# A change to a kernel

A Trainium2 kernel in raw Bass. Each change is traced through the code before it is run; then its result is given, and at the end why.

## The inputs

From the reference program:

~~~python
D_MODEL = 1024
BATCH = 1
SEQ = 256
DEPTH = 2
N_EVEN = (DEPTH + 1) // 2
N_ODD = DEPTH // 2
NORM_EPS = 1e-6
HEAD_DIM = 64
ROPE_DIM = HEAD_DIM // 4
ROPE_THETA = 500000.0
MASK_NEG = -1e30
RWKV_HEADS = 8
RWKV_WIDTH = RWKV_HEADS * HEAD_DIM
RWKV_DECAY_RANK = 32
RWKV_A_RANK = 32
RWKV_GATE_RANK = 96
RWKV_GN_EPS = 64e-5
RWKV_COLS = 3 * RWKV_WIDTH + RWKV_DECAY_RANK + RWKV_A_RANK + RWKV_GATE_RANK
RWKV_SPLITS = [RWKV_WIDTH, 2 * RWKV_WIDTH, 3 * RWKV_WIDTH, 3 * RWKV_WIDTH + RWKV_DECAY_RANK, 3 * RWKV_WIDTH + RWKV_DECAY_RANK + RWKV_A_RANK]
NSA_Q_HEADS = 8
NSA_KV_HEADS = 2
NSA_GROUP = NSA_Q_HEADS // NSA_KV_HEADS
NSA_WIDTH = NSA_Q_HEADS * HEAD_DIM
NSA_KV_WIDTH = NSA_KV_HEADS * HEAD_DIM
NSA_COLS = NSA_WIDTH + 6 * NSA_KV_WIDTH + 3 * NSA_Q_HEADS
NSA_SPLITS = [NSA_WIDTH + i * NSA_KV_WIDTH for i in range(7)]
CMP_BLOCK = 32
CMP_STRIDE = 16
CMP_HIDDEN = 2 * HEAD_DIM
SLC_BLOCK = 64
SLC_TOPN = 16
SLC_Q_CHUNK = 64
WINDOW = 512
WIN_BLOCK = 128
~~~

The reference program's inputs, by name, type and shape:

~~~text
x: float32 [1, 256, 1024]
norm_mix: float32 [2, 1024]
norm_ffn: float32 [2, 1024]
norm_final: float32 [1024]
hyb_w_in: float32 [1, 1024, 3000]
hyb_w_out: float32 [1, 1024, 1024]
rwkv_mu: float32 [1, 1696]
rwkv_w0: float32 [1, 512]
rwkv_w_up: float32 [1, 32, 512]
rwkv_a0: float32 [1, 512]
rwkv_a_up: float32 [1, 32, 512]
rwkv_g_up: float32 [1, 96, 512]
rwkv_k_k: float32 [1, 512]
rwkv_k_a: float32 [1, 512]
rwkv_r_k: float32 [1, 8, 64]
rwkv_gn_w: float32 [1, 512]
rwkv_gn_b: float32 [1, 512]
nsa_pe_k: float32 [1, 32, 64]
nsa_w1_k: float32 [1, 2048, 128]
nsa_b1_k: float32 [1, 128]
nsa_w2_k: float32 [1, 128, 64]
nsa_pe_v: float32 [1, 32, 64]
nsa_w1_v: float32 [1, 2048, 128]
nsa_b1_v: float32 [1, 128]
nsa_w2_v: float32 [1, 128, 64]
ssm_w_in: float32 [1, 1024, 5152]
ssm_conv_w: float32 [1, 4, 3072]
ssm_conv_b: float32 [1, 3072]
ssm_dt_bias: float32 [1, 32]
ssm_a_log: float32 [1, 32]
ssm_d: float32 [1, 32]
ssm_norm_w: float32 [1, 2048]
ssm_w_out: float32 [1, 2048, 1024]
moe_wg: float32 [2, 1024, 4]
moe_bg: float32 [2, 4]
moe_we: float32 [2, 1024, 32]
moe_be: float32 [2, 32]
moe_w_gate: float32 [2, 32, 1024, 512]
moe_w_up: float32 [2, 32, 1024, 512]
moe_w_down: float32 [2, 32, 512, 1024]
~~~

## The kernel

This version passes the check below. Parts that the changes do not touch are left out, as marked.

~~~python
import math
import numpy as np
import concourse.bass as bass
from concourse import mybir
from contextlib import ExitStack
F32 = mybir.dt.float32
F32R = mybir.dt.float32r
U32 = mybir.dt.uint32
I32 = mybir.dt.int32
ALU = mybir.AluOpType
ACT = mybir.ActivationFunctionType
AX = mybir.AxisListType
P = 128
D = 1024
SEQ = 256
HALVES = SEQ // P
KD = D // P
BANK = 512
NEG = -1e30
HEADS, HD = 8, 64
RW = HEADS * HD
W_RANK, A_RANK, G_RANK = 32, 32, 96
RWKV_COLS = 3 * RW + W_RANK + A_RANK + G_RANK
KV = 2
GQ = HEADS // KV
# ... lines 26 to 29 left out
NCMP, CBLK, CSTR = 15, 32, 16
# ... lines 31 to 33 left out
GROUPS = 4
# ... lines 35 to 39 left out
CAP, CAP_S = 64, 32
# ... lines 41 to 44 left out
FIXED = -(-NSLOT // CHUNKS)
BIG = 10
OVER = FIXED + 16
OVER_RING = 2
FIRST_KEY = 16384.0
def columns(spec):
    at, out = 0, {}
    for name, n in spec:
        out[name] = (at, n)
# ... lines 54 to 66 stand in the diff
                       ("ssm_d", DI // P), ("ssm_norm", DI // P),
                       ("rb0", 1), ("rb1", 1)])
ROWS, NROWS = columns([("mix0", D), ("ffn0", D), ("mix1", D), ("ffn1", D), ("final", D), ("gn_w", RW),
                       ("gn_b", RW), ("dt_bias", MH), ("a_log", MH)])
def shape_tables():
    c = np.zeros((P, NCONST), np.float32)
    def put(name, v):
        at, n = CONST[name]
        c[:, at:at + n] = v.reshape(P, n)
    i = np.arange(P)
    put("ident", np.eye(P))
    put("before", (i[:, None] < i[None, :]).astype(np.float32))
    put("upto", (i[:, None] <= i[None, :]).astype(np.float32))
    put("ones", np.ones((P, P)))
    head = np.arange(HEADS)
    put("headones", (i[:, None] // HD == np.arange(2)[None, :]).astype(np.float32))
    put("headsum", np.stack([head[None, :] == 2 * m + i[:, None] // HD for m in range(4)], 1).astype(np.float32))
    spread = np.zeros((P, 4, P), np.float32)
    for m in range(4):
        spread[:HEADS, m, :] = head[:, None] == 2 * m + i[None, :] // HD
    put("headspread", spread)
    loc, pos = i[:, None] % CHK, np.arange(CHK)
    put("ident64", (loc == pos[None, :]).astype(np.float32))
    put("strict_upto", np.concatenate([loc < pos[None, :], loc <= pos[None, :]], 1).astype(np.float32))
    put("slots", np.tile(np.arange(P) % CAP, (P, 1)))
    put("slots_s", np.tile(np.arange(P) % CAP_S, (P, 1)))
    e = np.arange(EXPERTS)
    put("key", np.tile(np.maximum(FIXED - e, 0) * FIRST_KEY - e, (P, 1)))
    put("scankeep", np.tile((np.arange(SEQ) % CHK != 0), (P, 1)))
    put("causal", np.concatenate([np.zeros((P, P)), np.where(i[None, :] <= i[:, None], 0, NEG)], 1))
    tok = i[:, None] + P * np.arange(HALVES)[None, :]
    end = np.arange(NCMP) * CSTR + CBLK - 1
    put("cmpok", (end[None, None, :] <= tok[:, :, None]).astype(np.float32))
    inv = np.power(np.float32(500000.0), -np.arange(ROPE_HALF, dtype=np.float32) * np.float32(2.0 / 16))
    ang = tok[:, :, None].astype(np.float32) * inv
    put("cos", np.cos(ang)), put("sin", np.sin(ang))
    cang = np.zeros((P, ROPE_HALF), np.float32)
    cang[:NCMP] = end[:, None].astype(np.float32) * inv
    put("ccos", np.cos(cang)), put("csin", np.sin(cang))
# ... lines 106 to 111 stand in the diff
    def __init__(self, key, new):
        self.key, self.n, self.new = key, 0, new
    def one(self, mark=None):
        self.n += 1
        if mark is not None:
            assert mark not in self.new, mark
            self.new[mark] = (self.key, self.n)
        return 1
def build(nc, a, known, new):
    ctx = ExitStack()
    sem = lambda name: ctx.enter_context(nc.semaphore(name))
    pe_done, act_done, dve_done, pool_done = sem("pe_done"), sem("act_done"), sem("dve_done"), sem("pool_done")
    sems = {"pe": pe_done, "act": act_done, "dve": dve_done, "pool": pool_done}
    E = {k: Count(k, new) for k in sems}
    PE, AC, DV, PO = E["pe"], E["act"], E["dve"], E["pool"]
    def at(*mark):
        who, n = known.get(mark, ("pe", 1))
        return sems[who], n
# ... lines 130 to 132 left out
    bank = [ctx.enter_context(nc.psum_tensor(f"bank{i}", [P, BANK], F32)) for i in range(4)]
# ... lines 134 to 137 left out
    def C(name, rows=P):
        o, n = CONST[name]
        return cst[0:rows, o:o + n] if o < SHARED else cst_hyb[0:rows, o - SHARED:o - SHARED + n]
    def FT(name, rows=P):
        o, n = FEAT[name]
        return feat[0:rows, o:o + n]
    def row_src(name):
        o, n = ROWS[name]
        return a["rows"][0:1, o:o + n].to_broadcast([P, n])
    turn = {"n": {}, "at": {}, "last": [None] * 8}
    def take(pe, *job, pool=tuple(range(8))):
        n = turn["n"].get(pool, 0)
        turn["n"][pool] = n + 1
        b = pool[n % len(pool)]
        if turn["last"][b] is not None:
            pe.wait_ge(*at("read", *turn["last"][b]))
        turn["last"][b] = job
        new[("bank",) + job] = ("pe", b)
        return bank[b]
    def bank_of(*job):
        return bank[known.get(("bank",) + job, ("pe", 0))[1]]
# ... lines 159 to 172 left out
    def norm_act(act, tag, junk, ss, std):
        from_sums = tag in ("mix1", "final")
        for t in (1, 0) if from_sums else (0, 1):
# ... lines 176 to 181 left out
            nc.scalar.activation(std[:, t:t + 1], ss[:, t:t + 1], ACT.Sqrt, scale=1.0 / D, bias=eps_n[:, 0:1]).then_inc(
                act_done, AC.one(("std", tag, t)))
    def norm_dve(dve, tag, std, rstd, hg, turns=True):
# ... lines 185 to 194 left out
        for t in range(HALVES):
# ... lines 196 to 200 left out
            if turns:
                nc.vector.tensor_scalar(diag[:, t, :], C("ident"), rstd[:, t:t + 1], None, ALU.mult).then_inc(
# ... lines 203 to 215 left out
    def turn_act(act, tag, dst, tiles):
        for t in range(HALVES):
            for q in range(tiles // 4):
                act.wait_ge(*at("turn", tag, t, q))
                nc.scalar.copy(dst[:, 4 * q:4 * q + 4, t * P:(t + 1) * P],
                               bank_of("turn", tag, t, q)[:, :].rearrange("p (k t) -> p k t", k=4)).then_inc(
                    act_done, AC.one(("read", "turn", tag, t, q)))
    s_ld = {n: sem("ld_" + n) for n in ("x", "small", "gain", "w0", "w1", "w2", "par", "nsaw", "wj", "out", "rw", "ident")}
# ... lines 224 to 248 left out
    ux = Area(AREA)("ux", [P, HALVES, KD, P])
# ... lines 250 to 253 left out
    hg_, uT_ = hg_("hg", [P, HALVES, D]), uT_("uT", [P, KD, SEQ])
# ... lines 255 to 272 left out
    wdt = Area(moe.at)("wdt", [P, KD, MH])
    sel = moe("sel", [P, HALVES, 2, CAP])
    gain = Area(moe.at + 4 * 2 * KD * CAP_S)("gain", [P, D])
    xg = moe("xg", [P, 2, KD, CAP])
    selw = moe("selw", [P, HALVES, 2, P])
    selT = moe("selT", [P, 2, SEQ])
    rw = Area(moe.at)("rw", [P, KD, LW])
# ... lines 280 to 303 left out
    def chunk_at(n):
        s, i = divmod(n, CHUNKS)
# ... lines 306 to 321 left out
    def main_piece(layer, s, c):
        n = unit_of(s, c)
        landed, count = LANDED[layer, n]
        return n % NSLOT, raw_main[landed], count
    hyb = Area(AREA)
    R4 = lambda name: hyb(name, [P, 4, SEQ])
    nsac = hyb("nsac", [P, HALVES, 4 * HD])
    zlo, lo3 = hyb("zlo", [P, 2, SEQ + 1]), hyb("lo3", [P, 2, SEQ])
# ... lines 330 to 336 stand in the diff
    par = hyb("par", [P, 4 * RW])
    hyb_fed = int((hyb.at - 2 * 4 * RW - AREA) // SLOT_BYTES)
    rn = hyb("rn", [HEADS, SEQ])
    rkw = hyb("rkw", [P, 4, 2])
    qT = hyb("qT", [P, 4, SEQ])
    kT = hyb("kT", [P, 2, KV, SEQ])
    cmpv = hyb("cmpv", [NCMP, KV, HD])
    kcT = hyb("kcT", [P, KV, NCMP])
    cpen = hyb("cpen", [P, HALVES, NCMP])
    pc = hyb("pc", [P, 2, HALVES, 4, NCMP])
# ... lines 347 to 365 left out
    gate = hyb("gate", [P, HALVES, RW])
    uT = hyb("uT", [P, KD, SEQ])
    qk = hyb("qk", [P, HALVES, 2 * HEADS, HD])
    bon = hyb("bon", [P, HALVES, HEADS])
    st8 = hyb("st8", [P, HALVES, HEADS])
    hyb_half = hyb.slots()
    mixr = hyb("mixr", [P, HALVES, RW])
# ... lines 373 to 378 stand in the diff
    w1 = front[:, :].rearrange("p (l m) -> p l m", m=P)
    ar = front[:, 0:2 * D].rearrange("p (c x s) -> p c x s", c=4, x=2)
    vt = front[:, 2 * D:3 * D].rearrange("p (t d) -> p t d", t=HALVES)
    kt = front[:, 3 * D:4 * D].rearrange("p (t d) -> p t d", t=HALVES)
    pre = flat(uT[:, 0:4, :], "k", "t").rearrange("p (t d) -> p t d", t=HALVES)
    SL = HALVES * HEADS
    ring_ = flat(wr[:, :, :, :], "g", "k", "n")
# ... lines 386 to 396 left out
    S = dd[:, :, :].rearrange("p j (c s) -> p j c s", c=4)
# ... lines 398 to 402 left out
    pcT = flat(mixr[0:NCMP, :, :], "t", "d").rearrange("p (n s) -> p n s", s=P)
# ... lines 404 to 414 left out
    UNITS = [(t, br, g) for t in range(HALVES) for br in range(2) for g in range(KV)]
# ... lines 416 to 419 left out
    at64 = lambda q: slice(CHK * q, CHK * q + CHK)
    head = lambda e, c: slice((2 * c + e) * HD, (2 * c + e + 1) * HD)
    chunk = lambda t, q: slice(t * P + CHK * q, t * P + CHK * (q + 1))
    tok = lambda t: slice(t * P, (t + 1) * P)
    with nc.Block(name="hyb", no_gpsimd_drain=True) as block:
        @block.sync
        def _(sp):
# ... lines 427 to 445 left out
            for x, n in enumerate("kv"):
                load(sp, "nsaw", w1[HD * x:HD * x + HD, :, :], a["nsa_w1_" + n][0].rearrange("(l d) m -> d l m", d=HD))
# ... lines 448 to 466 left out
        def _(dve):
# ... lines 468 to 473 left out
            def shifted(g, j):
# ... lines 475 to 478 left out
                for c in (c0, c0 + 1):
                    go(V.scalar_tensor_tensor(out=zz[:, c, :], in0=zz[:, c, :], scalar=FT("mu")[:, c:c + 1],
                                              in1=z[:, c, 1:SEQ + 1], op0=ALU.mult, op1=ALU.add), "zz", c)
            def shifted_lo(i, n, mu):
                dve.wait_ge(*at("read", "lo", i))
                did(V.tensor_tensor(lo3[0:n, i, :], zlo[0:n, i, 0:SEQ], zlo[0:n, i, 1:SEQ + 1], ALU.subtract))
                go(V.scalar_tensor_tensor(out=lo3[0:n, i, :], in0=lo3[0:n, i, :], scalar=FT(mu, n),
# ... lines 486 to 493 left out
            def scores(i):
# ... lines 495 to 498 left out
                mask = C("causal")[:, P:2 * P] if t == 0 else C("causal")
# ... lines 500 to 521 left out
            def compressed_turned(t):
                if t:
                    dve.wait_ge(*at("oc", 0))
                for e in range(2):
                    dve.wait_ge(*at("pcT", t, e))
                    go(V.tensor_copy(pcT[:, 4 * e:4 * e + 4, :],
                                     bank_of("pcT", t, e)[0:NCMP, :].rearrange("p (n s) -> p n s", n=4)),
                       "read", "pcT", t, e)
            def compressed_out(t):
                dve.wait_ge(*at("oc", t))
                did(V.tensor_tensor(otmp[:, :].rearrange("p (n i) -> p n i", i=HD),
                                    bank_of("oc", t)[:, :].rearrange("p (n i) -> p n i", i=HD),
                                    rep(gv[:, t, :, 0], HD, 2), ALU.mult), "read", "oc", t)
                did(V.tensor_tensor(mixn[:, t, :], mixn[:, t, :], otmp[:, :], ALU.add), "cmpout", t)
            nc.vector.memset(eps_n[:, 0:1], 1e-6)
            nc.vector.memset(eps_n[:, 1:2], GN_EPS)
# ... lines 538 to 543 stand in the diff
            norm_dve(dve, "mix0", std, rstd, u)
            dve.wait_ge(s_ld["small"], 48)
            ok = C("cmpok").rearrange("p (t n) -> p t n", t=HALVES)
            go(V.tensor_scalar(cpen[:, :, :], ok, 1.0, 1e30, ALU.subtract, ALU.mult))
            did(V.tensor_tensor(rkw[:, :, :], rep(C("headones"), 4), rep(FT("r_k"), 2, 2), ALU.mult), "rkw")
            dve.wait_ge(*at("read", "nsa", 1, 1))
            trig = [rep(C(n).rearrange("p (t d) -> p t d", t=HALVES), 2 * HEADS, 2) for n in ("cos", "sin")]
            rope(qk[:, :, :, :], *trig,
# ... lines 552 to 554 left out
            for g in range(KV):
                for half in range(2):
                    go(V.tensor_tensor(blk[:, 16 * half:16 * half + 16, g * NCMP:(g + 1) * NCMP],
                                       cT[:, g, 16 * half:16 * half + 16 * NCMP].rearrange("d (n b) -> d b n", b=16),
                                       rep(pe_[:, 16 * half:16 * half + 16], NCMP, 2), ALU.add), "blk", g, half)
# ... lines 560 to 562 left out
            for x in range(2):
                dve.wait_ge(*at("hsg", x))
                go(V.tensor_tensor(hid[:, x, :], hid[:, x, :], hsg[:, x, :], ALU.mult), "hid", x)
            shifted(NK, 1)
            dve.wait_ge(dve_done, DV.n)
            go(V.tensor_tensor(kk[:, :, :], k4, rep(FT("k_k"), SEQ, 2), ALU.mult))
            dve.wait_ge(*at("cmp"))
            go(V.tensor_copy(cmpk[:, :, :, :], rep(bank_of("cmp")[0:NCMP, 0:2 * HD].rearrange(
                "p (g d) -> p g d", g=KV), 2, 2)))
            did(V.tensor_copy(cmpv[:, :, :], bank_of("cmp")[0:NCMP, 2 * HD:4 * HD].rearrange("p (g d) -> p g d", g=KV)),
                "read", "cmp")
            ctrig = [rep(C(n, NCMP), 2 * KV) for n in ("ccos", "csin")]
            rope(cmpk[:, :, :, :].rearrange("p g x d -> p (g x) d"), *ctrig,
                 [crp[:, i, :].rearrange("p (n d) -> p n d", d=ROPE_HALF) for i in range(4)], "crope")
            for c in range(4):
                dve.wait_ge(*at("dcy", c))
                go(V.tensor_tensor_scan(cum[:, c, :], C("scankeep"), dcy[:, c, :], 0.0, ALU.mult, ALU.add))
# ... lines 580 to 584 left out
            go(V.tensor_copy(kcT[:, :, :], bank_of("kcT")[:, 0:KV * NCMP].rearrange("p (g n) -> p g n", g=KV)),
# ... lines 586 to 588 left out
            did(V.scalar_tensor_tensor(out=kp[:, :, :], in0=amt[:, :, :], scalar=-1.0, in1=rep(FT("k_a"), SEQ, 2),
# ... lines 590 to 596 left out
            for e in range(2):
                dve.wait_ge(*at("sc", e))
                for t in range(HALVES):
                    go(V.scalar_tensor_tensor(out=pc[:, e, t], in0=bank_of("sc", e)[
                        :, 4 * NCMP * t:4 * NCMP * (t + 1)].rearrange("p (m c) -> p m c", m=4), scalar=SCALE,
# ... lines 602 to 605 left out
            go(V.tensor_tensor(pcs, pcs, rep(cmx[:, :], NCMP, 2), ALU.subtract), "cexp_in")
# ... lines 607 to 621 left out
            go(V.tensor_copy(scl[:, :, :], dd[:, :, :].rearrange("p c (j s) -> p c j s", s=CHK)[:, :, :, CHK - 1]),
# ... lines 623 to 626 left out
            did(V.tensor_tensor(pcs, pcs, rep(cmx[:, :], NCMP, 2), ALU.mult))
# ... lines 628 to 633 left out
            lev0, levT = C("lev0"), C("levT").rearrange("p (l s) -> p l s", s=CHK)
            pair = C("strict_upto").rearrange("p (x s) -> p x s", x=2)
            for e in range(2):
                dve.wait_ge(*at("nn", e))
                go(V.tensor_tensor(split(tri)[:, :, e],
                                   bank_of("nn", e)[:, :].rearrange("p (t c s) -> p t c s", t=HALVES, c=4),
                                   rep(rep(lev0, 4), HALVES), ALU.mult), "read", "nn", e)
            dve.wait_ge(dve_done, DV.n)
            go(V.tensor_tensor(tri, tri, rep(C("ident64"), SL), ALU.add), "tri0")
# ... lines 643 to 651 left out
            go(V.tensor_tensor(lv[:, 1], nrb[:, :, 0, :], rep(levT[:, 1], SL), ALU.mult), "lvl", 1)
            did(V.tensor_tensor(triT, nrb[:, :, 0, :], rep(levT[:, 0], SL), ALU.mult))
            go(V.tensor_tensor(triT, triT, rep(C("ident64"), SL), ALU.add), "triT0")
# ... lines 655 to 661 left out
            def masked(l):
                if l > 1:
                    dve.wait_ge(*at("prod", l - 1, 1))
                go(V.tensor_tensor(lv[:, (l + 1) % 2], nrb[:, :, 0, :], rep(levT[:, l + 1], SL), ALU.mult),
                   "lvl", l + 1)
            def grown(l):
                for g in range(2):
                    for name, dst in (("dT", tri), ("dTT", triT)):
# ... lines 670 to 673 left out
                        go(V.tensor_tensor(sl, bank_of(name, l, g)[:, :].rearrange("p (c s) -> p c s", s=CHK), sl,
# ... lines 675 to 718 left out
            new[("read", "g", 0)] = new[("S", 1)]
            def maps(j):
                dve.wait_ge(*at("qm", j))
                both = bank_of("qm", j)[:, :].rearrange("p (c x s) -> p c x s", c=4, x=2)
                if j < NCHK - 1:
                    go(V.tensor_tensor(mt[:, j - 1], both[:, :, 1, :], rep(C("ident64"), 4), ALU.add), "mt", j)
                go(V.tensor_tensor(qt[:, j], both[:, :, 0, :], ar[:, :, 1, CHK * j:CHK * (j + 1)], ALU.add), "qt", j)
                new[("read", "qm", j)] = ("dve", DV.n)
# ... lines 727 to 731 left out
                did(V.tensor_tensor(S[:, j + 1], gs[:, j - 1], rep(scl[:, :, j], HD, 2), ALU.mult), "S", j + 1)
# ... lines 733 to 740 left out
            for t in range(HALVES):
                rows = slice(0, P) if t else slice(CHK, P)
                dve.wait_ge(*at("read", "y", t))
                for e in range(2):
                    dve.wait_ge(*at("qs", t, e))
                    go(V.tensor_tensor(byhead(mixr[rows, t, :])[:, e], byhead(mixr[rows, t, :])[:, e],
                                       bank_of("qs", t, e)[rows, 0:256].rearrange("p (c i) -> p c i", c=4),
# ... lines 748 to 766 left out
        def _(act):
# ... lines 768 to 771 left out
            A.copy(junk[:, 0:1], h[:, 0, 0:1]).then_inc(act_done, AC.one())
            new[("h", "mix0", 0)] = new[("h", "mix0", 1)] = ("act", AC.n)
            norm_act(act, "mix0", junk, ss, std)
            turn_act(act, "mix0", uT, KD)
            def columns_read(g, j):
                act.wait_ge(*at("feat", g, j))
                A.copy(z[:, 4 * g + 2 * j:4 * g + 2 * j + 2, 1:SEQ + 1],
                       bank_of("feat", g, j)[:, :].rearrange("p (c t) -> p c t", c=2)).then_inc(
                    act_done, AC.one(("read", "feat", g, j)))
            def exps(i):
                t, br, g = UNITS[i]
                act.wait_ge(*at("nmx", i))
                for n in range(GQ):
                    s = pr[:, i % 2, n, 0:P * (t + 1)]
                    o = 2 * (n % 2) + n // 2
                    A.activation(s, s, ACT.Exp, bias=nmx[:, i, n:n + 1], accum_out=den[:, i, o:o + 1]).then_inc(
                        act_done, AC.one())
                new[("exp", i)] = ("act", AC.n)
            def weights_read(i):
                for q in range(UNITS[i][0] + 1):
# ... lines 792 to 794 left out
                    A.copy(pT[:, i % 2, 4 * q:4 * q + 4, :], bank_of("ptT", i, q)[:, :].rearrange(
                        "p (n s) -> p n s", n=4)).then_inc(act_done, AC.one(("read", "ptT", i, q)))
            for t in range(HALVES):
                act.wait_ge(*at("nsa", 0, t))
                A.copy(qk[:, t, 0:HEADS, :], bank_of("nsa", 0, t)[:, :].rearrange("p (n d) -> p n d", d=HD)).then_inc(
                    act_done, AC.one(("read", "nsa", 0, t)))
            for t in range(HALVES):
                act.wait_ge(*at("nsa", 1, t))
                b = bank_of("nsa", 1, t)
                A.copy(qk[:, t, HEADS:2 * HEADS, :].rearrange("p (n x) d -> p n x d", x=2),
                       rep(b[:, 0:4 * HD].rearrange("p (n d) -> p n d", d=HD), 2, 2)).then_inc(act_done, AC.one())
                A.copy(nsac[:, t, :], b[:, 4 * HD:8 * HD]).then_inc(act_done, AC.one(("read", "nsa", 1, t)))
            for t in range(HALVES):
                act.wait_ge(*at("nsa", 2, t))
                A.copy(nsav[:, t, :], bank_of("nsa", 2, t)[:, 0:VG]).then_inc(act_done, AC.one(("read", "nsa", 2, t)))
            act.wait_ge(*at("cT"))
            A.copy(cT[:, :, :], bank_of("cT")[:, :].rearrange("p (g t) -> p g t", g=KV)).then_inc(
                act_done, AC.one(("read", "cT")))
            for i, (c0, n) in enumerate(LO):
                act.wait_ge(*at("lo", i))
                A.copy(zlo[0:n, i, 1:SEQ + 1], bank_of("lo", i)[0:n, 0:SEQ]).then_inc(
                    act_done, AC.one(("read", "lo", i)))
            for j in range(2):
                act.wait_ge(*at("qT", j))
                A.copy(qT[:, 2 * j:2 * j + 2, :], bank_of("qT", j)[:, :].rearrange("p (n t) -> p n t", n=2)).then_inc(
                    act_done, AC.one(("read", "qT", j)))
            for br in range(2):
                act.wait_ge(*at("kT", br))
                A.copy(kT[:, br, :, :], bank_of("kT", br)[:, :].rearrange("p (n t) -> p n t", n=2)).then_inc(
                    act_done, AC.one(("read", "kT", br)))
            act.wait_ge(*at("zlo", 0))
            A.activation(lo3[0:W_RANK, 0, :], lo3[0:W_RANK, 0, :], ACT.Tanh).then_inc(act_done, AC.one(("tanh",)))
            act.wait_ge(*at("zlo", 1))
            A.activation(lo3[0:G_RANK, 1, :], lo3[0:G_RANK, 1, :], ACT.Sigmoid).then_inc(act_done,
                                                                                      AC.one(("sgate",)))
# ... lines 830 to 842 stand in the diff
                i = A.activation(kk2[:, c, :], k4[:, c, :], ACT.Square, scale=FT("k_k")[:, c:c + 1])
            i.then_inc(act_done, AC.one(("kk2",)))
            for name, dst, bias in (("wup", dcy, "w0"), ("aup", amt, "a0")):
                for j in range(2):
                    act.wait_ge(*at(name, j))
                    for c in (2 * j, 2 * j + 1):
                        A.activation(dst[:, c, :], bank_of(name, j)[:, (c % 2) * SEQ:(c % 2 + 1) * SEQ], ACT.Sigmoid,
                                     bias=FT(bias)[:, c:c + 1]).then_inc(
                            act_done, AC.one(("dcy" if dst is dcy else "amt", c)))
                    new[("read", name, j)] = ("act", AC.n)
# ... lines 853 to 861 left out
            for t in range(HALVES):
                act.wait_ge(*at("gup", t))
                A.copy(gate[:, t, :], bank_of("gup", t)[:, :]).then_inc(act_done, AC.one(("read", "gup", t)))
# ... lines 865 to 872 left out
            def by_slot(name, dst, t):
                act.wait_ge(*at(name, t))
                A.copy(dst[:, slot(t, 0, 0):slot(t, 2, 0), :].rearrange("p (e c) s -> p e c s", e=2),
                       byslot(bank_of(name, t))).then_inc(act_done, AC.one(("read", name, t)))
            def by_token(name, dst, t):
                act.wait_ge(*at(name, t))
                A.copy(dst[:, t, :], bank_of(name, t)[:, :]).then_inc(act_done, AC.one(("read", name, t)))
            def products_read(l):
                for g in range(2):
# ... lines 882 to 884 left out
                    A.copy(prod[:, HEADS * g:HEADS * g + HEADS, :],
                           bank_of("prod", l, g)[:, :].rearrange("p (c s) -> p c s", s=CHK)).then_inc(
                        act_done, AC.one(("read", "prod", l, g)))
            act.wait_ge(*at("bon"))
            A.copy(bon[:, :, :], bank_of("bon")[:, 0:2 * HEADS].rearrange("p (t n) -> p t n", t=2)).then_inc(
# ... lines 890 to 908 left out
            for t in range(HALVES):
                act.wait_ge(*at("akv", t))
                A.copy(xr_[:, slot(t, 0, 0):slot(t, 2, 0), 1, :],
# ... lines 912 to 920 left out
            for t in range(HALVES):
                act.wait_ge(*at("wu", t, 0))
                A.copy(wu[:, slot(t, 0, 0):slot(t, 0, 4), :, :],
# ... lines 924 to 926 left out
            for j in range(1, NCHK - 1):
                act.wait_ge(*at("g", j))
                A.copy(gs[:, j - 1], bank_of("g", j)[:, 0:256].rearrange("p (c i) -> p c i", c=4)).then_inc(
# ... lines 930 to 933 left out
            for t in range(HALVES):
                act.wait_ge(*at("turnn", t))
                A.copy(srcn[:, :, tok(t)], bank_of("turnn", t)[:, :].rearrange("p (k t) -> p k t", k=4)).then_inc(
                    act_done, AC.one(("read", "turnn", t)))
            for t in range(HALVES):
                act.wait_ge(*at("gnsum", t))
                A.activation(st8[:, t, :], st8[:, t, :], ACT.Sqrt, scale=1.0 / HD, bias=eps_n[:, 1:2]).then_inc(
                    act_done, AC.one(("gnsqrt", t)))
            for t in range(HALVES):
                act.wait_ge(*at("turnr", t))
                A.copy(srcr[:, :, tok(t)], bank_of("turnr", t)[:, :].rearrange("p (k t) -> p k t", k=4)).then_inc(
                    act_done, AC.one(("read", "turnr", t)))
        @block.tensor
        def _(pe):
            T = nc.tensor
            left, right = (0, 1, 2, 3), (4, 5, 6, 7)
            ident = C("ident")
# ... lines 951 to 953 left out
            def by_tokens(g, n):
                w = weights(g)
                for t in range(HALVES):
                    b = take(pe, "nsa", g, t, pool=left)
                    for k in range(KD):
                        i = T.matmul(b[:, 0:n], uT[:, k, tok(t)], w[:, k, 0:n], start=(k == 0), stop=(k == KD - 1))
                    i.then_inc(pe_done, PE.one(("nsa", g, t)))
            def by_channels(g, kind, j):
                w = weights(g)
                b = take(pe, "feat", kind, j, pool=left)
                for c in range(2):
                    for k in range(KD):
                        i = T.matmul(b[:, c * SEQ:(c + 1) * SEQ], w[:, k, (2 * j + c) * P:(2 * j + c + 1) * P],
                                     uT[:, k, :], start=(k == 0), stop=(k == KD - 1))
                i.then_inc(pe_done, PE.one(("feat", kind, j)))
                if j:
                    new[("group", g)] = ("pe", PE.n)
# ... lines 971 to 975 left out
            turn_pe(pe, "mix0", u, KD)
# ... lines 977 to 980 left out
            new[("group", 0)] = ("pe", PE.n)
            by_tokens(1, 512)
            new[("group", 1)] = ("pe", PE.n)
            by_tokens(2, VG)
            pe.wait_ge(*at("read", "nsa", 1, 1))
            turned(("cT",), [nsac[:, t, tok(g)] for g in range(KV) for t in range(HALVES)], left)
            for x, (o, m) in enumerate(LO):
                b = take(pe, "lo", x, pool=left)
                for k in range(KD):
                    i = T.matmul(b[0:m, 0:SEQ], wr[:, 0, k, o:o + m], uT[:, k, :], start=(k == 0), stop=(k == KD - 1))
                i.then_inc(pe_done, PE.one(("lo", x)))
            new[("group", 2)] = ("pe", PE.n)
            pe.wait_ge(*at("rope"))
            two = lambda t, n: flat(qk[:, t, n:n + 2, :], "n", "d")
            for j in range(2):
                turned(("qT", j), [two(t, 4 * j + 2 * m) for m in range(2) for t in range(HALVES)], left)
            for br in range(2):
# ... lines 998 to 1016 stand in the diff
            pe.wait_ge(*at("tanh"))
            for x, name in enumerate(("wup", "aup")):
                lo = slice(W_RANK * x, W_RANK * (x + 1))
                for j in range(2):
                    b = take(pe, name, j, pool=right)
                    for c in (2 * j, 2 * j + 1):
                        i = T.matmul(b[:, (c % 2) * SEQ:(c % 2 + 1) * SEQ], par[lo, c * P:(c + 1) * P], lo3[lo, 0, :],
                                     start=True, stop=True)
                    i.then_inc(pe_done, PE.one((name, j)))
            pe.wait_ge(*at("hid", 1))
            b = take(pe, "cmp", pool=left)
            for x in range(2):
                for g in range(KV):
                    i = T.matmul(b[0:NCMP, (2 * x + g) * HD:(2 * x + g + 1) * HD],
                                 hid[:, x, g * NCMP:(g + 1) * NCMP], w2[:, x, :], start=True, stop=True)
# ... lines 1032 to 1034 left out
            for c in range(4):
                i = T.matmul(b[0:HEADS, 0:SEQ], C("headsum")[:, HEADS * c:HEADS * c + HEADS], kk2[:, c, :],
# ... lines 1037 to 1039 left out
            b = take(pe, "kcT", pool=left)
            for g in range(KV):
                i = T.transpose(b[:, g * NCMP:(g + 1) * NCMP], flat(cmpk[:, g, :, :], "x", "d"),
                                ident[0:NCMP, 0:NCMP])
            i.then_inc(pe_done, PE.one(("kcT",)))
            by_channels(4, NR, 0)
            def scores(i):
                t, br, g = UNITS[i]
                w = P * (t + 1)
                bs = [take(pe, "s", i, e, pool=left) for e in range(2)]
                for m in range(2):
                    for e in range(2):
                        o = T.matmul(bs[e][:, m * w:(m + 1) * w], qT[at64(e), 2 * g + m, tok(t)],
# ... lines 1053 to 1055 left out
            def weights_turned(i):
                pe.wait_ge(*at("exp", i))
                for q in range(UNITS[i][0] + 1):
                    turned(("ptT", i, q), [pr[:, i % 2, n, tok(q)] for n in range(GQ)], left)
            def attended(i):
                t, br, g = UNITS[i]
                pe.wait_ge(*at("read", "ptT", i, t))
                b = take(pe, "o", i, pool=left)
                v0 = br * KV * HD + g * HD
# ... lines 1065 to 1070 left out
            def compressed_turned(t):
                for e in range(2):
                    pe.wait_ge(*at("pc", e))
                    b = take(pe, "pcT", t, e, pool=left)
                    for m in range(4):
                        i = T.transpose(b[0:NCMP, m * P:(m + 1) * P], pc[:, e, t, m, :], ident)
                    i.then_inc(pe_done, PE.one(("pcT", t, e)))
            def compressed_out(t):
                pe.wait_ge(*at("read", "pcT", t, 1))
                b = take(pe, "oc", t, pool=left)
# ... lines 1081 to 1087 left out
            bs = [take(pe, "sc", e, pool=left) for e in range(2)]
            for t in range(HALVES):
                for m in range(4):
                    for e in range(2):
                        i = T.matmul(bs[e][:, (4 * t + m) * NCMP:(4 * t + m + 1) * NCMP], qT[at64(e), m, tok(t)],
# ... lines 1093 to 1102 left out
            for j in range(2):
                b = take(pe, "rnb", j, pool=right)
                for c in (2 * j, 2 * j + 1):
                    i = T.matmul(b[:, (c % 2) * SEQ:(c % 2 + 1) * SEQ], C("headspread", HEADS)[:, c * P:(c + 1) * P],
# ... lines 1107 to 1112 left out
            def against(name, left_):
                for t in range(HALVES):
                    bs = [take(pe, name, t, e, pool=right) for e in range(2)]
                    for c in range(4):
                        for e in range(2):
                            for q in range(2):
                                i = T.matmul(bs[e][at64(q), 2 * c * CHK:2 * (c + 1) * CHK].rearrange(
# ... lines 1120 to 1124 left out
            bs = [take(pe, "nn", e, pool=right) for e in range(2)]
            for t in range(HALVES):
                for c in range(4):
                    for e in range(2):
                        for q in range(2):
                            i = T.matmul(bs[e][at64(q), (t * 4 + c) * CHK:(t * 4 + c + 1) * CHK],
# ... lines 1131 to 1149 left out
            def squares(b, g, left_, right_):
                for s in range(HEADS):
                    for q in range(2):
                        i = T.matmul(b[at64(q), s * CHK:(s + 1) * CHK], left_[at64(q), HEADS * g + s, :],
# ... lines 1154 to 1221 left out
            for t in range(HALVES):
                pe.wait_ge(*at("read", "dTT", LAST, t))
                for e in range(2):
                    b = take(pe, "wu", t, e, pool=right)
                    for c in range(4):
                        for q in range(2):
                            i = T.matmul(b[at64(q), 2 * c * CHK:2 * (c + 1) * CHK], triT[at64(q), slot(t, e, c), :],
# ... lines 1229 to 1241 left out
            def queries(j):
                t, q = j // 2, j % 2
                b = take(pe, "qm", j, pool=right)
                for c in range(4):
                    for e in range(2):
                        i = T.matmul(b[at64(e), 2 * c * CHK:2 * (c + 1) * CHK], wu[at64(q), slot(t, e, c), 0, :],
# ... lines 1248 to 1260 left out
            def carried(j, bs, last):
                q = j % 2
                for c in range(4):
                    for e in range(2):
                        i = T.matmul(bs[e][at64(q), c * HD:(c + 1) * HD], qt[at64(e), j, c, :], S[at64(e), j, c, :],
# ... lines 1266 to 1268 left out
            def step(j):
# ... lines 1270 to 1291 left out
            step(1)
# ... lines 1293 to 1295 left out
            step(2)
            pe.wait_ge(*at("out", 7))
            for t in range(HALVES):
                turned(("turnn", t), [mixn[:, t, tok(c)] for c in range(4)], left)
# ... lines 1300 to 1305 left out
            js = [[take(pe, "join", "hyb", t, c, pool=left) for c in range(2)] for t in range(HALVES)]
# ... lines 1307 to 1340 left out
    def experts(layer, then):
        tag = f"ffn{layer}"
        new[("h", tag, 0)] = new[("h", tag, 1)] = ("dve", DV.n)
        ids = C("slots")[:, 0:EXPERTS]
# ... lines 1345 to 1349 left out
        def router_act(act):
# ... lines 1351 to 1353 left out
            turn_act(act, tag, uT_, KD)
            act.wait_ge(*at("logits", tag))
            S.activation(lgT[:, :], bank_of("logits", tag)[:, 0:SEQ], ACT.Identity, bias=FT(f"rb{layer}")).then_inc(
                act_done, AC.one(("read", "logits", tag)))
            act.wait_ge(*at("de", tag))
            for t in range(HALVES):
                S.activation(gex[:, t, :], bank_of("folded", tag)[:, t * LG:t * LG + EG], ACT.Exp, bias=ngm[:, t:t + 1],
# ... lines 1361 to 1363 left out
        def router_pe(pe):
            T = nc.tensor
            for t in range(HALVES):
                pe.wait_ge(*at("h", tag, t))
                for n in range(2):
                    i = T.matmul(bank[ACC[2 * t + n]][:, :], C("ident"), h[:, t, n * BANK:(n + 1) * BANK], start=True,
                                 stop=False)
            i.then_inc(pe_done, PE.one(("opened", tag)))
            turn_pe(pe, tag, hg_, KD, pool=FREE)
# ... lines 1373 to 1375 left out
            for k in range(KD):
                lo = LW * (k % 2)
                i = T.matmul(b[lo:lo + LW, 0:SEQ], rw[:, k, :], uT_[:, k, :], start=(k < 2), stop=(k >= KD - 2))
            i.then_inc(pe_done, PE.one(("logits", tag)))
            pe.wait_ge(*at("read", "logits", tag))
            b = take(pe, "folded", tag, pool=(TURN_BANK,))
            for t in range(HALVES):
                i = T.matmul(b[:, t * LG:(t + 1) * LG], lgT[:, t * P:(t + 1) * P], C("ident64")[:, 0:LG], start=True,
                             stop=True)
            i.then_inc(pe_done, PE.one(("folded", tag)))
            for j in range(3):
                T.matmul(bank[GU_BANK][:, :], C("ident"), cst[:, 0:BANK], start=True, stop=True)
            pe.wait_ge(*at("hit", tag))
            b = take(pe, "rank", tag, pool=(SIDE_BANK,))
            T.matmul(b[:, 0:HALVES * EXPERTS], C("before"), hit[:, :, :], start=True, stop=False)
            T.matmul(b[:, EXPERTS:2 * EXPERTS], C("ones"), hit[:, 0, :], start=False, stop=True).then_inc(
                pe_done, PE.one(("rank", tag)))
            b = take(pe, "count", tag, pool=(Y_BANK,))
            for t in range(HALVES):
                i = T.matmul(b[:, 0:EXPERTS], C("ones"), hit[:, t, :], start=(t == 0), stop=(t == HALVES - 1))
            i.then_inc(pe_done, PE.one(("count", tag)))
        def router_dve(dve):
# ... lines 1398 to 1405 left out
            for t in range(HALVES):
                go(V.tensor_scalar(ux[:, t], hg_[:, t, :].rearrange("p (q k) -> p k q", k=KD), rstd_[:, t:t + 1], None,
                                   ALU.mult), "uhi", tag, t)
            dve.wait_ge(*at("folded", tag))
            lg = bank_of("folded", tag)[:, 0:HALVES * LG].rearrange("p (t c) -> p t c", t=HALVES)
# ... lines 1411 to 1453 left out
        def counts_dve(dve):
# ... lines 1455 to 1460 left out
            did(V.scalar_tensor_tensor(out=key[:, 0, :], in0=counted, scalar=float(EXPERTS), in1=C("key"), op0=ALU.mult,
# ... lines 1462 to 1504 left out
        def act_pass(act, ps, b0, p0, plan, opens=False):
# ... lines 1506 to 1525 left out
            def run(t):
                small, next_small, first, last = pair_of(plan, t)
                n, to = (CAP_S, sg_s) if small else (CAP, sg[:, :, :])
                for odd in range(2):
                    e = t * 2 + odd
                    act.wait_ge(S["used"], USES * (b0 + e) + 2)
                    nc.scalar.copy(gus[:, :, :], bank[GU_BANK][:, :].rearrange("p (q j) -> p j q", j=4)).then_inc(
# ... lines 1533 to 1899 left out
    with nc.Block(name="ssm", no_gpsimd_drain=True) as block:
# ... lines 1901 to 2023 left out
                go(V.tensor_copy(h[:, t, :], sums[:, t, :]), "read", "sums", t)
# ... lines 2025 to 2107 left out
        def _(act):
# ... lines 2109 to 2116 left out
            def conv_silu(h):
                G, j = XJ[h]
                for c in (4 * G + 2 * j, 4 * G + 2 * j + 1):
                    act.wait_ge(*at("conv", c))
                    A.activation(xc(c), xc(c), ACT.Silu, bias=FT("conv_b")[:, c:c + 1]).then_inc(
                        act_done, AC.one(("xc", c)))
            def tokens_read(g):
                for t in range(HALVES):
# ... lines 2125 to 2127 left out
                    A.copy(xt[:, g % 2, t, :], bank_of("xt", g, t)[:, :]).then_inc(
# ... lines 2129 to 2142 left out
            def root(g):
# ... lines 2144 to 2146 left out
                A.activation(rs[:, :], bank_of("sum", g)[:, 0:SEQ], ACT.Sqrt, scale=1.0 / BANK,
                             bias=eps_n[:, 2:3]).then_inc(act_done, AC.one(("ysqrt", g)))
# ... lines 2149 to 2156 left out
            A.activation(dtv[:, :, :], dtv[:, :, :], ACT.Ln, bias=1.0).then_inc(act_done, AC.one(("ln1p",)))
# ... lines 2158 to 2219 left out
        def _(pe):
# ... lines 2221 to 2255 left out
            def total(g):
                parts = 1 if g < GROUPS - 1 else 4
                pe.wait_ge(*at("added" if parts == 1 else "square", g))
# ... lines 2259 to 2286 left out
            T.matmul(b[:, MH:2 * MH], C("upto"), ad[:, 1, :], start=False, stop=True).then_inc(
# ... lines 2288 to 2380 left out
def kernel(**inputs):
# ... lines 2382 to 2386 left out
    rows = _np.zeros((1, NROWS), _np.float32)
# ... lines 2388 to 2411 left out
    part = lambda at, n: _np.arange(RWKV_COLS + at, RWKV_COLS + at + n)
# ... lines 2413 to 2422 left out
        at, _ = FEAT[f"rb{i}"]
# ... lines 2424 to 2426 left out
    for last in (False, True):
# ... lines 2428 to 2431 left out
        new = {}
# ... lines 2433 to 2436 left out
~~~

## The check

Each version is built for the chip and then run in the instruction-level simulator with its race detector on. The run must end, and the outputs must be finite and agree with the reference within bounds. A version can fail by a data race, a semaphore race, a deadlock, NaN or inf, wrong values, a read of memory that it has not written, or a refusal by the build. The simulator fills memory that was never written with NaN and refuses most reads of bytes that still belong to an earlier tile.

## Change 1, to the kernel above

~~~diff
--- before.py
+++ after.py
@@ -54,13 +54,14 @@
         at += n
     return out, at
 CHK = 64
+BLK = 32
 NCHK = SEQ // CHK
 LEVELS = range(1, 6)
 CONST, NCONST = columns([("ident", 128), ("before", 128), ("upto", 128), ("ones", 128),
                          ("ident64", CHK), ("slots", 128), ("slots_s", 128), ("key", 32),
                          ("headones", 2), ("headsum", 32), ("headspread", 512), ("scankeep", 256), ("strict_upto", 2 * CHK),
                          ("causal", 256), ("cmpok", 30), ("cos", 16), ("sin", 16), ("ccos", 8), ("csin", 8),
-                         ("lev0", CHK), ("levT", 6 * CHK)])
+                         ("lev0", CHK), ("levT", 6 * CHK), ("fold", BLK)])
 SHARED = CONST["headones"][0]
 FEAT, NFEAT = columns([("mu", 12), ("mu_wa", 1), ("mu_g", 1), ("w0", 4), ("a0", 4), ("k_k", 4),
                        ("k_a", 4), ("r_k", 4), ("b1_k", 1), ("b1_v", 1), ("conv_w", 4 * NXT), ("conv_b", NXT),
@@ -106,6 +107,7 @@
     lev = np.stack([(loc >> (l + 1) == pos[None, :] >> (l + 1)) & (loc >> l & 1 == 1)
                     & (pos[None, :] >> l & 1 == 0) for l in range(6)], 1).astype(np.float32)
     put("lev0", lev[:, 0])
+    put("fold", (i[:, None] % BLK == np.arange(BLK)[None, :]).astype(np.float32))
     put("levT", np.tile(lev[:CHK].transpose(2, 1, 0), (2, 1, 1)))
     return c
 class Count:
@@ -330,7 +332,7 @@
     cT = hyb("cT", [P, KV, SEQ])
     w2 = hyb("w2", [P, 2, HD])
     pe_ = hyb("pe_", [P, CBLK])
-    blk = hyb("blk", [P, CBLK, KV * NCMP])
+    blk = hyb("blk", [P, CBLK, BLK])
     hid, hsg = hyb("hid", [P, 2, KV * NCMP]), hyb("hsg", [P, 2, KV * NCMP])
     cmpk = hyb("cmpk", [NCMP, KV, 2, HD])
     crp = hyb("crp", [NCMP, 4, 2 * KV * ROPE_HALF])
@@ -373,6 +375,7 @@
     amt, dcy = R4("amt"), R4("dcy")
     wr = hyb("wr", [P, 2, KD, BANK])
     cst_hyb = hyb("cst_hyb", [P, NCONST - SHARED])
+    hid4 = hyb("hid4", [P, 2, P])
     flat = lambda ap, *dims: ap.rearrange("p " + " ".join(dims) + " -> p (" + " ".join(dims) + ")")
     u = front[:, 0:2 * D].rearrange("p (t d) -> p t d", t=HALVES)
     junk = front[:, 3 * D:4 * D]
@@ -538,6 +541,7 @@
             nc.vector.memset(eps_n[:, 2:3], 1e-5)
             nc.vector.memset(eps_n[:, 3:4], 0.0)
             nc.vector.memset(z[:, :, 0:1], 0.0)
+            nc.vector.memset(blk[:, :, KV * NCMP:BLK], 0.0)
             nc.vector.memset(zlo[:, :, 0:1], 0.0).then_inc(dve_done, DV.one(("consts",)))
             dve.wait_ge(s_ld["ident"], 16)
             dve.wait_ge(s_ld["x"], 16)
@@ -830,13 +834,17 @@
             A.activation(gts[:, :, :], nsav[:, :, 4 * HD:4 * HD + 24], ACT.Sigmoid).then_inc(act_done,
                                                                                           AC.one(("gates",)))
             columns_read(NK, 0)
+            act.wait_ge(*at("hid", "parts"))
+            for x in range(2):
+                A.copy(hid4[:, x, :], bank_of("hid", "part", x)[:, 0:P]).then_inc(
+                    act_done, AC.one(("read", "hid", "part", x)))
+            act.wait_ge(*at("hid", "mm"))
             for x, n in enumerate("kv"):
-                act.wait_ge(*at("hid", "mm", x))
-                A.activation(hsg[:, x, :], bank_of("hid", "mm", x)[:, 0:KV * NCMP], ACT.Sigmoid,
-                             bias=FT("b1_" + n)).then_inc(act_done, AC.one())
-                A.activation(hid[:, x, :], bank_of("hid", "mm", x)[:, 0:KV * NCMP], ACT.Identity,
-                             bias=FT("b1_" + n)).then_inc(act_done, AC.one(("hsg", x)))
-                new[("read", "hid", "mm", x)] = ("act", AC.n)
+                folded = bank_of("hid", "mm")[:, BLK * x:BLK * x + KV * NCMP]
+                A.activation(hsg[:, x, :], folded, ACT.Sigmoid, bias=FT("b1_" + n)).then_inc(act_done, AC.one())
+                A.activation(hid[:, x, :], folded, ACT.Identity, bias=FT("b1_" + n)).then_inc(
+                    act_done, AC.one(("hsg", x)))
+            new[("read", "hid", "mm")] = ("act", AC.n)
             columns_read(NK, 1)
             act.wait_ge(*at("zz", 7))
             for c in range(4):
@@ -998,19 +1006,25 @@
                 turned(("kT", br), [two(t, HEADS + 4 * br + 2 * g) for g in range(KV) for t in range(HALVES)], left)
             by_channels(3, NK, 0)
             pe.wait_ge(*at("blk", 1, 1))
-            bs = [take(pe, "hid", "mm", x, pool=left) for x in range(2)]
+            bs = [take(pe, "hid", "part", x, pool=left) for x in range(2)]
+            for l in range(CBLK):
+                q = slice(BLK * (l % 4), BLK * (l % 4) + BLK)
+                for x in range(2):
+                    rows = slice(HD * x, HD * x + HD)
+                    i = T.matmul(bs[x][q, 0:P], blk[rows, l, :], w1[rows, l, :], start=(l < 4), stop=(l >= CBLK - 4))
+            i.then_inc(pe_done, PE.one(("hid", "parts")))
             w = weights(3)
             b = take(pe, "feat", NK, 1, pool=left)
-            for l in range(CBLK):
-                for x in range(2):
-                    i = T.matmul(bs[x][:, 0:KV * NCMP], w1[HD * x:HD * x + HD, l, :], blk[HD * x:HD * x + HD, l, :],
-                                 start=(l == 0), stop=(l == CBLK - 1))
-                    if l == CBLK - 1:
-                        i.then_inc(pe_done, PE.one(("hid", "mm", x)))
-                if l % 2:
-                    c, step = divmod(l // 2, KD)
-                    i = T.matmul(b[:, c * SEQ:(c + 1) * SEQ], w[:, step, (2 + c) * P:(3 + c) * P], uT[:, step, :],
-                                 start=(step == 0), stop=(step == KD - 1))
+            for c in range(2):
+                for k in range(KD):
+                    i = T.matmul(b[:, c * SEQ:(c + 1) * SEQ], w[:, k, (2 + c) * P:(3 + c) * P], uT[:, k, :],
+                                 start=(k == 0), stop=(k == KD - 1))
+                if c == 0:
+                    pe.wait_ge(*at("read", "hid", "part", 1))
+                    f = take(pe, "hid", "mm", pool=left)
+                    for x in range(2):
+                        i = T.matmul(f[:, BLK * x:BLK * x + BLK], hid4[:, x, :], C("fold"), start=True, stop=True)
+                    i.then_inc(pe_done, PE.one(("hid", "mm")))
             i.then_inc(pe_done, PE.one(("feat", NK, 1)))
             new[("group", 3)] = ("pe", PE.n)
             pe.wait_ge(*got("par"))
~~~

### Trace

1. Diff by hunk.
- Constants: `BLK = 32`; column group `fold` of width 32 is added at the end of CONST.
- Tables: `put("fold", ...)` fills [128, 32].
- `blk` goes from [P, 32, 30] to [P, 32, 32].
- New SBUF buffer `hid4` [P, 2, 128] after `cst_hyb`.
- DVE: memset of `blk[:, :, 30:32]` before the `consts` increment.
- ACT: waits `("hid","parts")`, copies two banks to `hid4`, waits `("hid","mm")`, then runs four activations from one bank; marks `("read","hid","part",x)` and `("read","hid","mm")`.
- PE: the 64 products get swapped operands and 32-partition outputs; feat NK 1 is no longer interleaved with them; a fold matmul pair is added; pool `left` gets one take more.

2. Table. `i[:, None] % 32 == arange(32)` has shape [128, 32], and `reshape(P, n)` with n = 32 accepts it. Row p has its one at column p % 32. `fold` lies after `headones`, so `C("fold")` reads `cst_hyb`, sized `NCONST - SHARED`, which grows with it. The load line is left out.

3. Is `cst_hyb` landed before PE reads `fold`? DVE runs `dve.wait_ge(s_ld["small"], 48)` before `C("cmpok")`, which is in the same buffer, and before the `blk` adds. PE waits `at("blk", 1, 1)` before the products, so the load is ordered before PE through DVE. This holds if cmpok and fold come in one load or all within the 48.

4. Space. `blk` grows by 32*2*4 = 256 bytes, `cst_hyb` by 128, `hid4` takes 1024: 1408 bytes per partition. The total cannot be formed from the printed lines. `hyb_fed` and `hyb_half` are computed from the allocator position, so they move with it. `hyb_fed` rounds down; the body of `slots()` is not printed. `hid4` is at the top of the area and is used early, long before expert weights could matter there.

5. Are all of `blk`'s 32 columns written? The adds write `g * NCMP:(g + 1) * NCMP`, which is 0:15 and 15:30, for halves 0:16 and 16:32 of the l axis. The memset writes 30:32 for all l and all partitions. It is earlier on DVE than the add whose count PE waits for, and is followed by waited-on increments, including `consts`. No NaN column remains.

6. Products, by hand. l=0: q=0:32; x=0 uses rows 0:64, x=1 rows 64:128. lhsT is `blk[rows, 0, :]`, K=64, M=32; rhs is `w1[rows, 0, :]`, N=128; output [32, 128] matches `bs[x][q, 0:P]`. l=3: q=96:128, start true. l=4: q=0:32, start false, adds onto l=0. l=17: q=32:64, middle. l=27: stop false. l=28..31: stop true. Each quadrant gets eight l values, one first.

7. Does the start of l=1 clear the bits of l=0 in the same bank? The Trainium skill's PSUM page gives the zero region as the bank times the 32-partition quadrants written, and says groups in different quadrants are independent. l=0 writes only partitions 0..31 and l=1 only 32..63, so every quadrant keeps its sum. M=32 fills the quadrant exactly, so no inactive partition keeps a stale value.

8. Do two row tiles meet in one bank? x=0 is at array rows 0..63 and goes to `bs[0]`; x=1 is at rows 64..127 and goes to `bs[1]`. The banks differ because two successive takes from a pool of four differ. All matmuls into one bank share one row tile. The output starts 0, 32, 64, 96 are positions that the TensorE page lists as legal column tiles; row starts 0 and 64 likewise. A tile of 64 rows by 32 columns is a mixed size; the parent already mixes 32 rows with 128 columns in `wup`.

9. Bank rotation. Call feat NK 0's bank a. Then part 0 is a+1, part 1 is a+2, feat NK 1 is a+3, and `("hid","mm")` returns to a. Its take waits `("read","feat",NK,0)`, which `columns_read(NK, 0)` on ACT supplies before the `hid parts` wait. `cmp` next takes a+1 and waits for `("read","hid","part",0)`, which exists. Later jobs shift by one bank. The four `join` takes cover all of `left` whatever the rotation, and the ffn `h` marks stand after them. The printed left-pool jobs look banks up through `bank_of`.

10. Can the new PE wait lock? PE waits `("read","hid","part",1)` after eight feat matmuls. ACT reaches that copy after qT, kT, `zlo` 0 and 1, gates, feat NK 0 and `("hid","parts")`. The PE items among them were issued earlier. The `zlo` marks come from DVE, whose line positions are left out; yet they must precede DVE's `hsg` wait and `shifted(NK, 1)`, since ACT makes both of those only after its `zlo` waits. They likewise cannot need feat NK 0's read. So nothing there needs the blocked PE instructions. PE's `weights(3)` was already called for NK 0. No cycle is visible.

11. Last matmul and marks. In the c loop the fold assigns `i` only at c=0; the c=1 k loop reassigns it, so `("feat", NK, 1)` increments on the true last matmul. c=1's start clears bits of its bank after c=0's sum is complete, and data stays. `("hid","mm")` increments on the x=1 fold, after x=0 in order. Every new `at` name is created: `parts`, `part` reads, `mm`. It does not collide with DVE's `("hid", x)`. The removed `("hid","mm",x)` has no printed reader left.

12. Fold values. out[m, n] is the sum over p of hid4[p, m] times fold[p, n], that is the four quadrants' rows n, n+32, n+64, n+96: all 32 l. The result is [128 hidden, 32 blocks], the layout the old product had. ACT reads columns 0:30 and 32:62 with the bias per partition, matching `hid[:, x, :]`'s 30. The second fold's start=True clears only bits; x=0's data stays in 0:32.

13. Ordering of `hid4`: ACT writes x=0 then x=1, each with an increment; PE waits for the second. While ACT reads a+1 and a+2, PE writes a+3 only. While ACT reads bank a, PE is in a+3, then waits before reuse. K=128, M=128, N=32, fp32, both operands in SBUF, is legal.

14. `w1` and `blk` are now finished earlier on PE than before. Later reuse of `front` as `ar` follows `hsg` or later counts, which stand behind `("hid","mm")` and so behind the products.

15. Weighing: no fault found. The riskiest access is the quadrant-wise accumulation in one bank, closed by `start=(l < 4)` with q = l % 4; next is the read of padding columns, closed by the memset of `blk[:, :, KV * NCMP:BLK]`. What stays open is 1408 bytes of unseen space and the builder's acceptance of partition 96. The forecast is a pass.

Verdict before the run: it passes the check (chance of passing: 83 in 100).

### Result

The version passed the check. It also gave the right result on a Trainium2 chip.

## Why change 1 passed

A near version failed with a data race:

~~~text
PsumBankConflict: PSUM bank conflict (core 0): Activation READ(bank1) and the earlier PE WRITE(bank1) both use PSUM bank 5, partitions 0-31, and nothing orders them: the earlier instruction is PE instruction #190 and engine Activation is only synchronized with PE instructions through #189.
Prior Instruction I-1156 :  PE Matmult out=[dt.float32@bank1_set+32:[[512, 128], [1, 32]]] in=[dt.float32@cst_hyb_147_set+1712:[[1744, 128], [1, 32]], dt.float32@hid4_148_set+128:[[256, 128], [1, 128]]] start_tensor_calc=True stop_tensor_calc=True tile_size=(128, 128) tile_position=(0, 0)  update:S[pe_done]++1
[cut]
~~~

From that version to this one:

~~~diff
--- before.py
+++ after.py
@@ -839,6 +839,6 @@
                 A.copy(hid4[:, x, :], bank_of("hid", "part", x)[:, 0:P]).then_inc(
                     act_done, AC.one(("read", "hid", "part", x)))
+            act.wait_ge(*at("hid", "mm"))
             for x, n in enumerate("kv"):
-                act.wait_ge(*at("hid", "mm", x))
                 folded = bank_of("hid", "mm")[:, BLK * x:BLK * x + KV * NCMP]
                 A.activation(hsg[:, x, :], folded, ACT.Sigmoid, bias=FT("b1_" + n)).then_inc(act_done, AC.one())
@@ -1024,6 +1024,6 @@
                     f = take(pe, "hid", "mm", pool=left)
                     for x in range(2):
-                        T.matmul(f[:, BLK * x:BLK * x + BLK], hid4[:, x, :], C("fold"), start=True,
-                                 stop=True).then_inc(pe_done, PE.one(("hid", "mm", x)))
+                        i = T.matmul(f[:, BLK * x:BLK * x + BLK], hid4[:, x, :], C("fold"), start=True, stop=True)
+                    i.then_inc(pe_done, PE.one(("hid", "mm")))
             i.then_inc(pe_done, PE.one(("feat", NK, 1)))
             new[("group", 3)] = ("pe", PE.n)
~~~

The easiest place to break is the shared bank of the fold. Both fold products, x=0 in columns 0:32 and x=1 in 32:64, write the one bank that `take(pe, "hid", "mm", pool=left)` returns, and Activation then reads that bank. The near version counted each product separately and waited inside the loop, `act.wait_ge(*at("hid", "mm", x))`. After the x=0 count Activation read columns 0:30 while PE could still write the x=1 columns. Its message says so: Activation is synchronized "only ... through #189", the conflicting writer is PE instruction #190, whose input is `hid4_148_set+128` (x=1), output at `bank1_set+32`, on PSUM bank 5, partitions 0-31. The columns are disjoint, but the rule, from the PSUM skill page and enforced by the message, goes by bank and quadrant, not address.

Here one increment, `i.then_inc(pe_done, PE.one(("hid", "mm")))`, sits on the x=1 product, and one `act.wait_ge(*at("hid", "mm"))` stands before the loop. The TensorE page has matmuls complete in program order, so that count covers both writes.

The partial sums are kept by `start=(l < 4)`: each of the four quadrants gets one first matmul, and the zero region is bank times quadrants written. The two partial banks share one count, `("hid", "parts")`, taken on the last product.

The trace in hindsight. The forecast was right. Step 11 decided the shared-bank risk: the increment stands on the x=1 fold, after x=0. It did not name the bank-level conflict that this prevents, and step 13 places PE in a+3 while Activation reads bank a without saying that the single count after both folds is what makes this so for the fold bank. Its line is also loose: while Activation reads feat NK 0 from bank a, PE may be writing the partial products in a+1 and a+2, and after feat NK 1 it may write `right` banks; none of these is bank a. The last step ranks other accesses as riskiest. Steps 6, 7 and 12 close the accumulation and fold values correctly. The recount holds: 256 + 128 + 1024 = 1408 bytes, eight l values per quadrant. Steps 3, 4, 10 and 14 rested on left-out lines: the constant load, the space total, the `zlo` marks and the reuse of `front`. The result settles the space and the acceptance of partition 96, and the chip run gave the right values.

To carry over. When several matmuls fill disjoint columns of one PSUM bank and another engine reads it, check that the reader's first wait covers the last matmul into that bank and quadrant, not only the one that wrote its columns.
